# A change to a kernel

A Trainium2 kernel in raw Bass. Each change is traced through the code before it is run; then its result is given, and at the end why.

## The inputs

From the reference program:

~~~python
D_MODEL = 1024
BATCH = 1
SEQ = 128
DEPTH = 1
DEC_BATCH = 1
DEC_SEQ = 1024
PAST_LEN = 128
GRID_W = 64
ML_HEADS = 4
ML_DK = 128
ML_DV = 128
ML_WIDTH = ML_HEADS * ML_DV
HG_HEADS = 4
HG_DK = 128
HG_DV = 128
HG_WIDTH = HG_HEADS * HG_DV
AT_HEADS = 8
AT_KV_HEADS = 2
AT_GROUP = AT_HEADS // AT_KV_HEADS
AT_HD = 64
AT_WIDTH = AT_HEADS * AT_HD
N_BRANCH = 3
BRANCH_W = ML_WIDTH
FFN_HIDDEN = -(-8 * D_MODEL // (3 * 256)) * 256
CHUNK = 64
Q_BLOCK = 128
ROPE_THETA = 10000.0
EPS = 1e-6
IN_SIZES = (ML_HEADS * ML_DK, ML_HEADS * ML_DK, ML_WIDTH, ML_WIDTH, 2 * 2 * ML_HEADS,
            HG_HEADS * HG_DK, 2 * HG_HEADS * HG_DK, HG_WIDTH, HG_WIDTH,
            AT_HEADS * AT_HD, AT_KV_HEADS * AT_HD, AT_KV_HEADS * AT_HD, N_BRANCH * D_MODEL)
IN_COLS = 2 * ML_HEADS * ML_DK + 2 * ML_WIDTH + 4 * ML_HEADS + 3 * HG_HEADS * HG_DK + 2 * HG_WIDTH + (AT_HEADS + 2 * AT_KV_HEADS) * AT_HD + N_BRANCH * D_MODEL
~~~

The reference program's inputs, by name, type and shape:

~~~text
x_prompt: float32 [1, 128, 1024]
x_sample: float32 [1, 1024, 1024]
c: float32 [1, 1024]
cache_k: float32 [1, 1, 128, 2, 64]
cache_v: float32 [1, 1, 128, 2, 64]
state_ml_C: float32 [1, 1, 2, 4, 128, 128]
state_ml_n: float32 [1, 1, 2, 4, 128]
state_ml_m: float32 [1, 1, 2, 4]
state_hg_S: float32 [1, 1, 2, 4, 128, 128]
c_ctx: float32 [1024]
w_ada: float32 [1, 1024, 6144]
b_ada: float32 [1, 6144]
norm1_g: float32 [1, 1024]
norm2_g: float32 [1, 1024]
w_in: float32 [1, 1024, 8464]
ml_gate_b: float32 [1, 2, 2, 4]
ml_norm_g: float32 [1, 512]
hg_lb_logits: float32 [1, 2, 512]
hg_norm_g: float32 [1, 512]
q_norm_g: float32 [1, 64]
k_norm_g: float32 [1, 64]
w_branch: float32 [1, 3, 512, 1024]
w_out: float32 [1, 1024, 1024]
w_ffn_in: float32 [1, 1024, 5632]
w_ffn_out: float32 [1, 2816, 1024]
final_g: float32 [1024]
~~~

## The kernel

This version passes the check below. Parts that the changes do not touch are left out, as marked.

~~~python
from contextlib import ExitStack
import concourse.bass as bass
import numpy as np
from concourse import mybir
F32 = mybir.dt.float32
F32R = mybir.dt.float32r
I32 = mybir.dt.int32
BF16 = mybir.dt.bfloat16
ALU = mybir.AluOpType
ACT = mybir.ActivationFunctionType
AX = mybir.AxisListType
P = 128
D = 1024
KD = D // P
CTX, LAT = 128, 1024
T = CTX + LAT
NT = T // P
TH = T // 3
HT = T // 2
AW = HT + 64
# ... lines 21 to 28 left out
NP = NH // 2
# ... lines 30 to 44 left out
def three_passes(pe, out, lhs, rhs, first, last, onto=False):
    for n, (a, b) in enumerate(HL):
        mm = pe.matmul(out, lhs[a], rhs[b], start=first and n == 0, stop=last and n == 2, skip_group_check=onto)
    return mm
# ... lines 49 to 59 left out
    def sb(self, name, shape, dt=F32):
        return self.stack.enter_context(self.nc.sbuf_tensor(f"{self.tag}_{name}", shape, dt))
# ... lines 62 to 67 left out
class Chain:
    def __init__(self, eng, sem):
        self.eng, self.sem, self.n = eng, sem, 0
        self.i, self.per, self.base = None, 0, 0
    def __call__(self, ins):
        ins.then_inc(self.sem, 1)
        self.n += 1
        self.eng.wait_ge(self.sem, self.value())
# ... lines 76 to 92 left out
def columns(v, link, g, cols, n, done, lo=0, hi=KD):
    b0 = 24 * n
    cols = cols.rearrange("p (t v) -> p t v", v=2)
    shift, scale = slice(lo, hi), slice(KD + lo, KD + hi)
# ... lines 97 to 100 left out
    v.tensor_tensor(g.mod[:, 2 * n + 1, lo:hi, :], cols[:, shift, :], wide(g.vcol[:, b0 + lo:b0 + hi]), ALU.add).then_inc(done, 1)
def front(nc, g):
    io, ps = g.io, g.ps
# ... lines 104 to 108 left out
    with Phase(nc, "prj") as ph:
# ... lines 110 to 122 left out
        junk = stage[:, 1024:2048]
        mg = ph.sb("mg", [P, NT, 2, GR])
        rows = ph.sb("rows", [80, P])
        sig = ph.sb("sig", [P, 16])
        ss, ms, rstd, half = (ph.sb(n, [P, NT]) for n in ("ss", "ms", "rstd", "half"))
# ... lines 128 to 181 left out
        def _(sp):
# ... lines 183 to 196 left out
            for src in (io["b_ada"], io["norm1_g"], io["norm2_g"], io["c_ctx"], io["c"]):
                n = src.shape[0] // P
                sp.dma_start(rows[at:at + n, :], src.rearrange("(r c) -> r c", c=P)).then_inc(rows_in, 16)
# ... lines 200 to 213 left out
            for b in range(1, NB):
# ... lines 215 to 224 left out
                if b == 5:
# ... lines 226 to 236 left out
                    with nc.allow_non_contiguous_dma(reason="a few small columns"):
                        for d in range(2):
                            sp.dma_start(g.decay_dram[:, d, :], dec[32 * d:32 * d + HEADS, :]).then_inc(gout, 16)
                            sp.dma_start(g.outs["ml_m"][:, d:d + 1], ctx_m[32 * d:32 * d + HEADS, :]).then_inc(gout, 16)
# ... lines 241 to 247 left out
        def _(gp):
            gp.memset(g.ident[:], 0.0).then_inc(pool, 1)
            gp.memset(half[:], -0.5).then_inc(pool, 1)
# ... lines 251 to 255 left out
            for n, (t0, nt) in enumerate(GROUPS):
                gp.wait_ge(squared, t0 + nt)
                gp.tensor_scalar(ms[:, t0:t0 + nt], ss[:, t0:t0 + nt], 1.0 / D, EPS, ALU.mult, ALU.add).then_inc(pool, 1)
                gp.wait_ge(pool, 3 + n)
                gp.tensor_tensor(rstd[:, t0:t0 + nt], ms[:, t0:t0 + nt], half[:, t0:t0 + nt], ALU.pow).then_inc(rstd_done, 1)
# ... lines 261 to 266 left out
        def _(pe):
            def turn(n):
# ... lines 269 to 272 left out
                if gi_ == 2:
                    bank = 4 + n % 2
# ... lines 275 to 278 left out
                else:
                    bank = n % 4
# ... lines 281 to 300 left out
            def tile(b, i):
# ... lines 302 to 304 left out
                bank = n % 6
# ... lines 306 to 344 left out
            pe.transpose(VCOL, rows[:], g.ident[0:80, 0:80]).then_inc(vcol_mm, 1)
# ... lines 346 to 418 left out
        def _(act):
            def square(i):
                if i:
                    act.wait_ge(squared, i)
                act.activation(junk, xt[:, i, :], ACT.Square, accum_out=ss[:, i:i + 1]).then_inc(squared, 1)
# ... lines 424 to 427 left out
            def modulate(n, k):
# ... lines 429 to 437 left out
                act.activation(full[:, k, at], x, ACT.Identity,
                               bias=g.mod[:, 1, k, who:who + 1], scale=g.mod[:, 0, k, who:who + 1]).then_inc(h_full, 1)
# ... lines 440 to 447 left out
            def put_tok(b, i):
                n = NT * b + i
                slot = n % 6
                bank = BANK0[i] if b == 0 else (n - NT) % 6
# ... lines 452 to 461 left out
                act.activation(tst[slot][:, 0:width], ps[:, bank, 0:width], FN[b]).then_inc(t_ev, 1)
# ... lines 463 to 497 left out
            for b in range(1, TB):
                if b not in BLOCKS:
                    hi(b + 1)
                for i in range(NT):
# ... lines 502 to 504 left out
                    if b == 1 and i == 7:
                        act.wait_ge(absd, 1)
                        act.activation(cum, cum, ACT.Exp, scale=-1.0).then_inc(lns, 1)
# ... lines 508 to 529 left out
        def _(v):
# ... lines 531 to 538 left out
            def scale(n):
                t0, nt = GROUPS[n]
                v.wait_ge(rstd_done, n + 1)
                for i in range(t0, t0 + nt):
                    v.tensor_scalar(xt[:, i, :], xt[:, i, :], rstd[:, i:i + 1], None, ALU.mult).then_inc(xs_done, 1)
# ... lines 544 to 655 left out
class Fill:
    def __init__(self, nc, hs, g, rows):
        sb = lambda name, shape, dt=F32: hs.enter_context(nc.sbuf_tensor(f"fill_{name}", shape, dt))
# ... lines 659 to 674 left out
        self.hi, self.lo, self.mm, self.ev = (sem(n) for n in ("hi", "lo", "mm", "ev"))
        self.g, self.rows, self.count = g, rows, len(rows)
        self.tiles = self.count + 2
        self.at = {"PE": 0, "ACT": 0, "DVE": 0, "SP": 0}
        self.pending = None
    def _next(self, who, n, most):
        lo = self.at[who]
        self.at[who] = min(lo + n, most)
        return range(lo, self.at[who])
    def bank(self, u):
# ... lines 685 to 701 left out
    def half(self, pe, b):
# ... lines 703 to 727 left out
    def store(self, act, n):
        for u in self._next("ACT", n, 3 * self.count):
# ... lines 730 to 733 left out
            act.activation(self.stage[t], self.g.ps[:, self.bank(u), 0:TH], ACT.Copy).then_inc(self.ev, 1)
# ... lines 735 to 747 left out
def mlstm(nc, g):
    io, ps = g.io, g.ps
    V1 = DK + 1
    SC, TR, CA, CB, YT, CT = range(6)
    OUT = (4, 0, 4)
    with Phase(nc, "mls") as ph:
# ... lines 754 to 764 left out
        cols = ph.sb("cols", [P, NT, 4])
# ... lines 766 to 768 left out
        sq = ph.sb("sq", [P, 3, P])
        ss, ms, rstd, half = (ph.sb(n, [P, NT]) for n in ("ss", "ms", "rstd", "half"))
# ... lines 771 to 773 left out
        sem = {n: ph.sem(n) for n in ("const", "r6", "wsl", "mol", "mask", "misc", "cols", "dx", "wsx", "qw", "smm", "pw",
# ... lines 775 to 780 left out
        def _(sp):
            gate = lambda h, lo, hi: g.gate_dram[h, lo:hi, :].rearrange("r t -> (r t)")
            def early(h):
# ... lines 784 to 788 left out
                for dst, src in ((ub[s][:].rearrange("p d t -> p (d t)"), gate(h, 0, 2).partition_broadcast(P)),
# ... lines 790 to 794 left out
                    sp.dma_start(dst, src).then_inc(loaded[s], 16)
# ... lines 796 to 820 left out
        def _(gp):
            for s in range(2):
                gp.memset(va[s][:, :, DK:V1], 1.0).then_inc(sem["const"], 1)
            gp.memset(half[:], -0.5).then_inc(sem["const"], 1)
# ... lines 825 to 832 left out
            for h in range(HEADS):
# ... lines 834 to 836 left out
                for d in range(2):
                    gp.dma_start(g.outs["ml_s"][d, h * P:h * P + P, :], st[:, d, 0, :]).then_inc(sem["cout"], 16)
                gp.wait_ge(sem["ms"], h + 1)
                gp.tensor_tensor(rstd[:], ms[:], half[:], ALU.pow).then_inc(sem["rstd"], 1)
            gp.wait_ge(sem["cout"], 32 * HEADS)
        @block.tensor
        def _(pe):
# ... lines 844 to 868 left out
            def out(h, n):
# ... lines 870 to 872 left out
                for d in range(2):
                    for j in range(3):
                        t = 3 * n + j
                        c = slice(t * P, t * P + P)
                        to = ps[:, OUT[n] + d, j * V1:j * V1 + V1]
# ... lines 878 to 881 left out
            def work(h):
# ... lines 883 to 904 left out
                pe.wait_ge(sem["cols"], 3 * h + 2)
# ... lines 906 to 924 left out
        def _(act):
            def columns_of(h):
# ... lines 927 to 929 left out
                act.activation(acol[:], c6[:, :, 0:2], ACT.Copy).then_inc(sem["cols"], 1)
                act.activation(cols[:], c6[:, :, 2:6], ACT.Exp).then_inc(sem["cols"], 1)
# ... lines 932 to 934 left out
                act.activation(decb[s][:], decb[s][:], ACT.Exp).then_inc(sem["cols"], 1)
                act.wait_ge(sem["cols"], 3 * h + 1)
# ... lines 937 to 946 left out
            def work(h):
# ... lines 948 to 955 left out
                for n in groups:
# ... lines 957 to 959 left out
                    act.activation(sq[:], y[:, 3 * n:3 * n + 3, :], ACT.Square).then_inc(sem["sq"], 1)
# ... lines 961 to 963 left out
                act.activation(ms[:], ss[:], ACT.Copy, bias=EPS, scale=1.0 / DK).then_inc(sem["ms"], 1)
# ... lines 965 to 972 left out
                act.activation(yt[:].rearrange("p (a n) -> p a n", a=3), ps[:, CA:CA + 3, 0:TH], ACT.Copy,
                               scale=gn[s][:, 0:1]).then_inc(sem["yte"], 1)
# ... lines 975 to 985 left out
        def _(v):
            link = Chain(v, sem["dve"])
            QS = DK ** -0.5
            def work(h):
                s = h % 2
                for n in groups:
# ... lines 992 to 997 left out
                    if n == 0:
                        v.wait_ge(sem["cols"], 3 * h + 3)
# ... lines 1000 to 1037 left out
                for n in groups:
# ... lines 1039 to 1051 left out
                    v.wait_ge(sem["sq"], 3 * h + n + 1)
                    if h and n == 0:
                        v.wait_ge(sem["ms"], h)
                    v.tensor_reduce(ss[:, three], sq[:], AX.X, ALU.add).then_inc(sem["ss"], 1)
                fill.split(v, 2)
                v.wait_ge(sem["rstd"], h + 1)
# ... lines 1058 to 1065 left out
def hgrn(nc, g):
    io, ps = g.io, g.ps
    LEVELS = 8
    OUT = (4, 5, 6)
    with Phase(nc, "hgr") as ph:
# ... lines 1071 to 1082 left out
        sq = tot[1][:, 0, 0:TH].rearrange("p (j c) -> p j c", j=3)
        ss, ms, rstd, half = (ph.sb(n, [P, NT]) for n in ("ss", "ms", "rstd", "half"))
# ... lines 1085 to 1096 left out
        def _(sp):
            def load(h):
# ... lines 1099 to 1102 left out
                for dst, src in ((q[s][:], g.feat_dram[(h + R_HQ) * P:(h + R_HQ) * P + P, :]),
# ... lines 1104 to 1107 left out
                    sp.dma_start(dst, src).then_inc(loaded[s], 16)
# ... lines 1109 to 1129 left out
        def _(gp):
            gp.memset(half[:], -0.5).then_inc(sem["const"], 1)
            gp.memset(ad[:], 0.0).then_inc(sem["const"], 1)
            for h in range(HEADS):
# ... lines 1134 to 1138 left out
                for d in range(2):
                    gp.dma_start(g.outs["hg_s"][d, h * P:h * P + P, :], st[:, d, 0, :]).then_inc(sem["cout"], 16)
                for n in range(3):
                    three = slice(3 * n, 3 * n + 3)
                    gp.wait_ge(sem["ms"], 3 * h + n + 1)
                    gp.tensor_tensor(rstd[:, three], ms[:, three], half[:, three], ALU.pow).then_inc(sem["rstd"], 1)
            gp.wait_ge(sem["cout"], 32 * HEADS)
        @block.tensor
        def _(pe):
            def level(h, l, dirs=(0, 1)):
                s = h % 2
                for d in dirs:
                    bank = 2 * (l % 2) + d
# ... lines 1152 to 1171 left out
            def work(h):
# ... lines 1173 to 1191 left out
                for d in range(2):
# ... lines 1193 to 1198 left out
                    for t in range(NT):
                        bank, col = 2 + 2 * d + t // 5, t % 5 * 64
# ... lines 1201 to 1263 left out
        def _(act):
            def retain(h):
# ... lines 1266 to 1268 left out
                act.activation(kp[:], hf[:], ACT.Sigmoid, scale=-1.0).then_inc(sem["gates"], 1)
                act.activation(tot[0][:], hf[:], ACT.Sigmoid).then_inc(sem["gates"], 1)
            def work(h):
                s = h % 2
                fill.store(act, 5)
                for d in range(2):
                    act.wait_ge(sem["lmm"], 16 * h + 12 + d + 1)
                    kb, qb = far_order(d)
                    for half_ in range(2):
                        at, to = 64 * half_ + 32 * kb, 64 * half_ + 32 * qb
# ... lines 1279 to 1282 left out
                for d in range(2):
                    act.wait_ge(sem["lmm"], 16 * h + 14 + d + 1)
                    kb, qb = far_order(d)
                    rows, to = slice(64 * kb, 64 * kb + 64), slice(64 * qb, 64 * qb + 64)
# ... lines 1287 to 1303 left out
                for n in range(3):
                    act.wait_ge(sem["omm"], 3 * h + n + 1)
                    act.activation(sq.rearrange("p j c -> p (j c)"), ps[:, OUT[n], 0:TH], ACT.Square).then_inc(sem["sq"], 1)
                    act.wait_ge(sem["ss"], 3 * h + n + 1)
                    act.activation(ms[:, 3 * n:3 * n + 3], ss[:, 3 * n:3 * n + 3], ACT.Copy, bias=EPS, scale=1.0 / DK
                                   ).then_inc(sem["ms"], 1)
# ... lines 1310 to 1327 left out
        def _(v):
# ... lines 1329 to 1337 left out
            def work(h):
# ... lines 1339 to 1395 left out
                for n in range(3):
                    three = slice(3 * n, 3 * n + 3)
                    v.wait_ge(sem["sq"], 3 * h + n + 1)
                    if h:
                        v.wait_ge(sem["ms"], 3 * h - 2 + n)
                    v.tensor_reduce(ss[:, three], sq, AX.X, ALU.add).then_inc(sem["ss"], 1)
# ... lines 1402 to 1405 left out
                for n in range(3):
                    three = slice(3 * n, 3 * n + 3)
                    v.wait_ge(sem["rstd"], 3 * h + n + 1)
# ... lines 1409 to 1422 left out
def attention(nc, g):
    io, ps = g.io, g.ps
# ... lines 1425 to 1430 left out
    with Phase(nc, "att") as ph:
# ... lines 1432 to 1468 left out
        use = lambda i, k: 2 + 5 * i + k
        branch_unit = lambda u: (4 * (u // 12) + u % 4, u % 12 // 4)
        @block.sync
        def _(sp):
# ... lines 1473 to 1479 left out
            with nc.allow_non_contiguous_dma(reason="rows of 64 values"):
# ... lines 1481 to 1488 left out
                for kv in range(KV):
                    src = g.tok_dram[:, C_AV + kv * HD:C_AV + kv * HD + HD]
                    sp.dma_start(va[:, 0:8, kv, 0:HD], src[CTX:T, :].rearrange("(t p) v -> p t v", p=P)).then_inc(sem["kv"], 16)
                    sp.dma_start(va[:, 9, kv, 0:HD], src[0:CTX, :]).then_inc(sem["kv"], 16)
# ... lines 1493 to 1496 left out
            sp.dma_start(g.outs["k"], kn[:, 0].rearrange("p h d -> p (h d)")).then_inc(sem["kout"], 16)
            sp.dma_start(g.outs["v"], g.tok_dram[0:CTX, C_AV:C_AV + KV * HD]).then_inc(sem["kout"], 16)
# ... lines 1499 to 1509 left out
        def _(gp):
# ... lines 1511 to 1514 left out
            gp.tensor_tensor(krs[:], kms[:], khalf[:], ALU.pow).then_inc(sem["kpow"], 1)
            gp.wait_ge(sem["qd"], 3)
            gp.tensor_tensor(qrs[:], qms[:], khalf[:, 0:AH], ALU.pow).then_inc(sem["qpow"], 1)
            def rope(n):
                gp.wait_ge(sem["qd"], 4 * n + 4 + 3)
                gp.tensor_tensor(qrs[:], qms[:], khalf[:, 0:AH], ALU.pow).then_inc(sem["qpow"], 1)
# ... lines 1521 to 1543 left out
        def _(pe):
# ... lines 1545 to 1569 left out
            for part in range(2):
                rows = (P, H1)[part]
# ... lines 1572 to 1588 left out
            for c in range(AH):
                kv, at = c // G, slice(c % G * P, c % G * P + P)
# ... lines 1591 to 1620 left out
            def scores(n, kv, j):
                pe.wait_ge(sem["ex"], 9 * n + j + 1)
                out, at = ps[:, ST + j % 3, :], slice(j * P, j * P + P)
# ... lines 1624 to 1640 left out
            def group(i, kv, more):
# ... lines 1642 to 1644 left out
                if more:
                    if kv == 0:
                        pe.wait_ge(sem["part"], 2 * i + 2)
                    else:
                        pe.wait_ge(sem["part"], 2 * i + 3)
# ... lines 1650 to 1667 left out
            pe.wait_ge(sem["part"], 1)
# ... lines 1669 to 1684 left out
        def _(act):
# ... lines 1686 to 1697 left out
            def branch_hi(c):
                act.wait_ge(sem[f"b0y{c}"], 16)
                at = slice(c * TH, c * TH + TH)
# ... lines 1701 to 1711 left out
            for n in range(12):
                act.wait_ge(sem["ktm"], n + 1)
                part, kv, (t0, nt) = n // 6, n // 3 % 2, ((0, 4), (4, 4), (8, 2))[n % 3]
                rows = (P, H1)[part]
                act.activation(kt[part][0:rows, kv, t0 * P:(t0 + nt) * P], ps[0:rows, n % 6, 0:nt * P], ACT.Copy).then_inc(sem["kte"], 1)
# ... lines 1717 to 1722 left out
            for c in range(AH):
                act.activation(prc[:, c * P:c * P + P], ps[:, 4 + c // G, c % G * P:c % G * P + P], ACT.Exp,
                               bias=mxc[:, c:c + 1], scale=QS).then_inc(sem["cex"], 1)
# ... lines 1726 to 1743 left out
            def group(i, kv, more):
# ... lines 1745 to 1747 left out
                for j in range(NT):
                    act.wait_ge(sem["s2"], 9 * n + j + 1)
                    act.wait_ge(sem["pv"], 9 * n + j + 1)
                    act.activation(pt[j % 3][:], ps[:, ST + j % 3, :], ACT.Exp, scale=QS).then_inc(sem["ex"], 1)
# ... lines 1752 to 1783 left out
        def _(v):
# ... lines 1785 to 1790 left out
            def branch_lo(c):
                v.wait_ge(sem["b0yh"], c)
                at = slice(c * TH, c * TH + TH)
# ... lines 1794 to 1804 left out
            for c, (e, t) in enumerate(((0, 0), (1, 1), (0, 1), (1, 0))):
# ... lines 1806 to 1836 left out
            def norm_b(n, table):
                v.wait_ge(sem["qpow"], n + 1)
                if table is not None:
# ... lines 1840 to 1860 left out
            split(0, sem["part"])
            split(1, sem["part"])
# ... lines 1863 to 1867 left out
            heads = lambda bank: ps[:, bank, 0:G * H1].rearrange("p (a n) -> p a n", a=G)
# ... lines 1869 to 1894 left out
            def tile(i, more, more2):
                for kv in range(KV):
                    if more:
# ... lines 1898 to 1902 left out
                        split(kv, sem["part"])
# ... lines 1904 to 1921 left out
def branch_tile(pe, ps, t, ws, y, banks=None, thirds=range(3)):
    ws = [x.rearrange("p (k n) -> p k n", k=4) for x in ws]
    banks = banks or [3 * (t % 2) + c for c in range(3)]
    for c in thirds:
        for k in range(4):
            mm = three_passes(pe, ps[:, banks[c], 0:TH], [x[:, k, t % 4 * P:t % 4 * P + P] for x in ws],
# ... lines 1928 to 1930 left out
QS_ = tuple(slice(64 * lo, 64 * hi) for lo, hi in Q)
def tail(nc, g):
    io, ps = g.io, g.ps
    KB, NB = 4, 3
    KH = KD // 2
    BL = 512
    with Phase(nc, "tail") as ph:
# ... lines 1938 to 1947 left out
        part = [g.xf[:, 4 + i, :] for i in range(2)]
# ... lines 1949 to 1955 left out
        LOW, HIGH = slice(0, KH), slice(KH, KD)
# ... lines 1957 to 1969 left out
        slot = {n: freer[:, 5 * D + D * i:6 * D + D * i] for i, n in enumerate(EARLY)}
        slot_f = {n: free[:, 5 * D + D * i:6 * D + D * i] for i, n in enumerate(EARLY)}
        WT0 = 2 * KH * HT
        slot |= {n: flat_wt[:, WT0 + D * i:WT0 + D * i + D] for i, n in enumerate(LATE_W)}
        weight_hi_lo = {n: [x[:, BL * s:BL * s + BL] for s in range(2)] for n, x in slot.items()}
        sums = [g.zf[:, 8 * T + BL * n:8 * T + BL * n + BL] for n in range(4)]
        block_of = lambda x, n: x[:, BL * n:BL * n + BL]
# ... lines 1977 to 1995 left out
        t2_w = [x_flat[:, BL * p:BL * p + BL] for p in range(NP)]
        o_w = [[freer[:, 5 * D:6 * D], freer[:, 6 * D:7 * D]], [g.zb[:, 9 * D:10 * D], g.zb[:, 10 * D:11 * D]],
               [flat_wt[:, 0:D], flat_wt[:, D:2 * D]]]
        a_w = [[freer[:, 7 * D:7 * D + AW], freer[:, 7 * D + AW:7 * D + 2 * AW]],
               [freer[:, 8 * D + 256:8 * D + 256 + AW], flat_wt[:, WT0 + D:WT0 + D + AW]],
               [flat_wt[:, 2 * D:2 * D + AW], flat_wt[:, 2 * D + AW:2 * D + 2 * AW]]]
        p1 = [flat_wtf[:, 3328 + BL * r:3328 + BL * r + BL] for r in range(2)] + [g.hole[:, BL * r:BL * r + BL] for r in range(2)]
        p7 = [x_flat[:, BL * r:BL * r + BL] for r in range(4)]
        y = [free[:, D * r:D * r + D] for r in range(4)] + [x_flat[:, 2 * D + D * r:3 * D + D * r] for r in range(4)]
        y += [free[:, 4 * D:5 * D]]
        g2, g2p, fg = (x_flat[:, D * n:D * n + D] for n in (6, 7, 8))
        tmp, junk = flat_wtf[:, 7552:7552 + BL], free[:, 5 * D + BL:6 * D]
        CX = 8
# ... lines 2009 to 2014 stand in the diff
                return t2_w[p]
            return (wrow[p], wrow[NP + p], None, wrow[p][:, BL:D], wrow[p][:, 0:BL], wrow[NP + p][:, 0:BL],
                    wrow[NP + p][:, BL:D])[n]
        def raw_operand(u):
            return a_raw[u % 4] if u else a_first
        def loads_of(u):
            return sum(32 if i < 2 * NP else 16 for i in range(u % 4, u + 1, 4))
        def sums_of(u):
# ... lines 2023 to 2029 stand in the diff
        done_in = [ph.sem(f"done_in{i}") for i in range(2)]
        bg_in = [ph.sem(f"bg_in{i}") for i in range(4)]
        wo_in = [ph.sem(f"wo_in{i}") for i in range(4)]
        x_in = [ph.sem(f"x_in{i}") for i in range(2)]
# ... lines 2034 to 2049 left out
        p1_mm, p1_kept, ctx_mm, last_mm = (ph.sem(n) for n in ("p1_mm", "p1_kept", "ctx_mm", "last_mm"))
        took, scaled_y, added, c_in = (ph.sem(n) for n in ("took", "scaled_y", "added", "c_in"))
        ctx_in, low_in, high_in = (ph.sem(n) for n in ("ctx_in", "low_in", "high_in"))
        y_sq, y_mean, y_rstd, y_done = (ph.sem(n) for n in ("y_sq", "y_mean", "y_rstd", "y_done"))
        y_out = ph.sem("y_out")
        APART = (6, 7, 2)
        GATES = [(n, t) for t in range(4) for n in range(2)] + [(1, t) for t in range(4, 8)]
        GATES += [(2, t) for t in range(4)] + [(n, t) for t in range(4, 8) for n in (0, 2)]
        place = {x: i for i, x in enumerate(GATES)}
        def turn_in(i):
            return {2: 0}.get(i, i - 1)
# ... lines 2061 to 2066 stand in the diff
            def stored(i):
                if i >= 2:
                    sp.wait_ge(taken, place[0, i - 2] + 1)
                sp.dma_start(done[i % 2], g.b0_dram[i * P:i * P + P, :]).then_inc(done_in[i % 2], 16)
# ... lines 2071 to 2141 left out
            def operand(u):
                n, p = divmod(u, NP)
                at, k = PRODUCTS[n][0], k_in[u % 4]
# ... lines 2145 to 2147 left out
                    if p == NP - 1:
                        sp.wait_ge(a_out[n], 32 * NP)
                    r = (NP * (3, 5)[n] + p) * P
                    sp.dma_start(raw_operand(u)[:, 0, :], g.a_dram[r:r + P, 0:64]).then_inc(k, 16)
# ... lines 2152 to 2172 stand in the diff
                sp.wait_ge(a_out[e], 32 * NP - 32)
            weight_row(0)
            operand(0)
            weight_row(1)
# ... lines 2177 to 2188 left out
            for u in range(4, NU):
# ... lines 2190 to 2194 left out
                if u == 7:
                    sp.dma_start(g2p, g.gate_rows[0, D:2 * D].partition_broadcast(P)).then_inc(c_in, 16)
                    sp.dma_start(g2, g.gate_rows[1, D:2 * D].partition_broadcast(P)).then_inc(c_in, 16)
                    sp.dma_start(fg, io["final_g"].partition_broadcast(P)).then_inc(c_in, 16)
                if u == 10:
# ... lines 2200 to 2203 left out
                    residual_in(CX, ctx_in)
# ... lines 2205 to 2207 left out
                    sp.wait_ge(t_done, 4 * NP)
                if u in (37, 38, 39, 40):
                    residual_in(u - 33, high_in)
                if u == 42:
# ... lines 2212 to 2219 stand in the diff
            gp.memset(half[:], -0.5).then_inc(pool, 1)
            for n in range(8 * NB):
                if n >= 4:
                    gp.wait_ge(taken, n - 3)
                r = (8 * GATES[n][0] + GATES[n][1]) * P
                gp.dma_start(bg[n % 4], g.bg_dram[r:r + P, :]).then_inc(bg_in[n % 4], 16)
            for i in range(NT):
                gp.wait_ge(squared, i + 1)
                gp.tensor_scalar(ms[:, i:i + 1], ss[:, i:i + 1], 1.0 / D, EPS, ALU.mult, ALU.add).then_inc(pool, 1)
                gp.wait_ge(pool, i + 2)
                gp.tensor_tensor(rstd[:, i:i + 1], ms[:, i:i + 1], half[:], ALU.pow).then_inc(rstd_done, 1)
# ... lines 2231 to 2252 left out
            def inverse(i, early, late, n):
                gp.wait_ge(y_sq, late)
                gp.wait_ge(y_mean, early)
                gp.tensor_tensor(ms[:, i:i + 1], ms[:, i:i + 1], sq[:, n:n + 1], ALU.add).then_inc(pool, 1)
                gp.wait_ge(pool, NT + 1 + (1 if i == CX else i - 2 if i >= 4 else i + 6))
                gp.tensor_tensor(rstd[:, i:i + 1], ms[:, i:i + 1], half[:], ALU.pow).then_inc(y_rstd, 1)
            for p in range(NP):
                gp.wait_ge(k_lo, 2 * p + 1)
                low, up = wrow[p][:, 0:BL], wrow[p][:, BL:D]
                gp.tensor_tensor(low, up, low, ALU.subtract).then_inc(t_done, 1)
            for p in range(NP):
# ... lines 2264 to 2267 left out
                low, up, other = wrow[p][:, 0:BL], wrow[p][:, BL:D], wrow[r][:, BL:D]
                gp.tensor_tensor(t2_w[p], other, low, ALU.subtract).then_inc(t_done, 1)
                gp.tensor_tensor(up, other, up, ALU.subtract).then_inc(t_done, 1)
            inverse(CX, 1, 2, 2 * CX + 1)
            for p in range(NP):
                low = wrow[NP + p][:, 0:BL]
                gp.wait_ge(k_lo, 2 * (NP + p) + 1)
                gp.wait_ge(t_done, NP + 2 * p + 1)
# ... lines 2276 to 2283 stand in the diff
                act.wait_ge(y_in[k], 16)
                act.activation(ys[n][:, k, :], ys[n][:, KB + k, :].bitcast(F32), ACT.Copy).then_inc(y_hi, 1)
            def weight_hi(n, s):
                act.wait_ge(w_in[s], 16)
# ... lines 2288 to 2322 left out
            def square(i):
# ... lines 2324 to 2326 left out
                act.activation(xs[i % 2], x1[i % 2], ACT.Square, accum_out=ss[:, i:i + 1]).then_inc(squared, 1)
            def normed(i):
                act.wait_ge(rstd_done, i + 1)
                act.activation(xs[i % 2], x1[i % 2], ACT.Copy, scale=rstd[:, i:i + 1]).then_inc(xs_done, 1)
# ... lines 2331 to 2358 left out
            for i in range(2, NT - 1):
# ... lines 2360 to 2364 left out
                if i == 3:
                    act.wait_ge(f_in[0], 16)
                    ffn_hi(0, block_of(raw[0], A11))
                    for n, at in ((1, 2), (3, 3), (4, 1)):
                        act.wait_ge(f_sum, at)
                        ffn_hi(n, slot_f[n][:, BL:2 * BL])
# ... lines 2371 to 2420 left out
            def operand_hi(u):
                n, p = divmod(u, NP)
                e, wide_w, lo = u % 3, D if n < 2 else BL, 0 if n < 2 else 2
# ... lines 2424 to 2429 left out
                act.activation(o_w[e][0][:, 0:wide_w], raw_weight(u), ACT.Copy).then_inc(k_hi, 1)
                act.wait_ge(k_in[u % 4], loads_of(u))
                act.activation(in_units(a_w[e][0])[:, lo:, :], raw_operand(u)[:, lo:, :], ACT.Copy).then_inc(k_hi, 1)
# ... lines 2433 to 2435 left out
            def square_y(i, h, at, n, early=0):
                act.wait_ge(added, at)
                if n > 1:
                    act.wait_ge(y_sq, n - 1)
                act.activation(junk, y[i][:, BL * h:BL * h + BL], ACT.Square, scale=1.0 / 32.0,
                               accum_out=sq[:, 2 * i + h:2 * i + h + 1]).then_inc(y_sq, 1)
                if early:
                    act.wait_ge(y_sq, n)
                    act.activation(ms[:, i:i + 1], sq[:, 2 * i + h:2 * i + h + 1], ACT.Copy, bias=EPS).then_inc(y_mean, 1)
# ... lines 2445 to 2455 left out
            for u in range(2, NU):
# ... lines 2457 to 2462 left out
                if u == 26:
                    square_y(CX, 0, 1, 1, 1)
                if u == 27:
                    square_y(CX, 1, 2, 2)
                if 28 <= u < 32:
                    square_y(u - 28, 0, u - 28 + 3, u - 28 + 3, 1)
                if u in (60, 62, 64, 66):
                    r = (u - 60) // 2
# ... lines 2471 to 2478 stand in the diff
            def branch_lo(n, k):
                x = ys[n]
                v.wait_ge(y_hi, k + 1)
                v.tensor_tensor(x[:, KB + k, :], x[:, KB + k, :].bitcast(F32), x[:, k, :].bitcast(F32), ALU.subtract).then_inc(y_lo, 1)
# ... lines 2483 to 2493 left out
            for n in (1, 2):
                for t in range(8):
# ... lines 2496 to 2510 left out
                    to, by = (x.rearrange("p (a n) -> p a n", a=3) for x in (into if n == 1 and t >= 4 else part[t % 2], bg[m % 4]))
                    if n == 1 and t == 2:
                        v.tensor_tensor(to[:, 0:2], ps[:, APART[0]:APART[0] + 2, 0:TH], by[:, 0:2], ALU.mult)
                        v.tensor_tensor(to[:, 2], ps[:, APART[2], 0:TH], by[:, 2], ALU.mult).then_inc(taken, 1)
                    else:
                        v.tensor_tensor(to, ps[:, 3 * (t % 2):3 * (t % 2) + 3, 0:TH], by, ALU.mult).then_inc(taken, 1)
# ... lines 2517 to 2519 left out
                    if n == 1 and t < 4:
                        link(v.tensor_tensor(into, into, part[t % 2], ALU.add))
                    if n == 2:
                        v.tensor_tensor(into, into, part[t % 2], ALU.add).then_inc(summed, 1)
# ... lines 2524 to 2551 left out
            def modulated(i):
# ... lines 2553 to 2559 left out
                v.tensor_tensor(x, ps[:, 4 + 2 * (i % 2):6 + 2 * (i % 2), :].rearrange("p a (k n) -> p (a k) n", n=P),
                                by(2, slice(0, KD)), ALU.mult).then_inc(scaled, 1)
# ... lines 2562 to 2623 left out
            def weights_first():
                r = raw[0]
                v.wait_ge(f_in[0], 16)
                v.tensor_tensor(slot_f[4][:, BL:2 * BL], block_of(r, A21), block_of(r, A22), ALU.add).then_inc(f_sum, 1)
                v.wait_ge(f_sum, 1)
                v.tensor_tensor(slot_f[1][:, BL:2 * BL], slot_f[4][:, BL:2 * BL], block_of(r, A11), ALU.subtract).then_inc(f_sum, 1)
                v.tensor_tensor(slot_f[3][:, BL:2 * BL], block_of(r, A11), block_of(r, A21), ALU.subtract).then_inc(f_sum, 1)
                v.wait_ge(f_sum, 3)
                ffn_lo(0, block_of(r, A11), 1)
                for n, at in ((1, 2), (3, 3), (4, 4)):
                    ffn_lo(n, slot_f[n][:, BL:2 * BL], at)
# ... lines 2635 to 2691 left out
            def operand_lo(u):
                n = u // NP
                e, wide_w, lo = u % 3, D if n < 2 else BL, 0 if n < 2 else 2
                v.wait_ge(k_hi, 2 * u + 1)
                v.tensor_tensor(o_w[e][1][:, 0:wide_w], raw_weight(u), o_w[e][0][:, 0:wide_w].bitcast(F32), ALU.subtract).then_inc(k_lo, 1)
# ... lines 2697 to 2699 left out
                v.tensor_tensor(in_units(a_w[e][1])[:, lo:, :], raw_operand(u)[:, lo:, :], in_units(a_w[e][0])[:, lo:, :].bitcast(F32),
                                ALU.subtract).then_inc(k_lo, 1)
            def gate_in(i, h, src, by, at, n, bank=True):
                v.tensor_tensor(tmp, src, by[:, BL * h:BL * h + BL], ALU.mult).then_inc(took if bank else scaled_y, 1)
                v.wait_ge(took if bank else scaled_y, at)
                part = y[i][:, BL * h:BL * h + BL]
                v.tensor_tensor(part, part, tmp, ALU.add).then_inc(added, 1)
                v.wait_ge(added, n)
            def norm(i, at):
                v.wait_ge(y_rstd, at)
                v.scalar_tensor_tensor(out=y[i], in0=y[i], scalar=rstd[:, i:i + 1], in1=fg,
                                       op0=ALU.mult, op1=ALU.mult).then_inc(y_done, 1)
# ... lines 2712 to 2749 left out
            for u in range(2, NU):
                operand_lo(u)
                if u == 23:
# ... lines 2753 to 2755 left out
                    for c in range(2):
                        gate_in(CX, c, ps[:, 6 + c, :], g2p, c + 1, c + 1)
                if 24 <= u < 28:
# ... lines 2759 to 2761 left out
                    gate_in(r, 0, ps[:, X[r], :], g2, 3 + r, 3 + r)
                if u == 32:
                    norm(CX, 1)
                if u in (35, 36):
                    v.wait_ge(k_mm, 3 * NP)
                    v.wait_ge(p1_kept, 4)
                    for r in (2 * u - 70, 2 * u - 69):
                        v.tensor_tensor(p1[r], p1[r], ps[:, Y[r], :], ALU.add).then_inc(took, 1)
                if 37 <= u < 41:
                    r = u - 37
                    v.wait_ge(took, 10)
                    gate_in(r, 1, p1[r], g2, r + 1, 7 + r, False)
                if u in (46, 47):
                    v.wait_ge(k_mm, 4 * NP)
                    v.wait_ge(t_done, 4 * NP)
                    for r in (2 * u - 92, 2 * u - 91):
                        v.tensor_tensor(p7[r], p1[r], ps[:, X[r], :], ALU.add).then_inc(took, 1)
                if 48 <= u < 52:
                    r = u - 48
                    v.wait_ge(high_in, 128)
                    gate_in(4 + r, 0, p1[r], g2, 5 + r, 11 + r, False)
                if u in (57, 59, 61, 63):
                    r = (u - 57) // 2
                    v.wait_ge(k_mm, 5 * NP)
                    v.wait_ge(took, 14)
                    v.tensor_tensor(p7[r], p7[r], ps[:, Y[r], :], ALU.add).then_inc(took, 1)
                    v.wait_ge(took, 15 + r)
                    gate_in(4 + r, 1, p7[r], g2, 9 + r, 15 + r, False)
                if 68 <= u < 72:
                    r = u - 68
                    v.wait_ge(k_mm, 6 * NP)
                    gate_in(4 + r, 0, ps[:, X[r], :], g2, 19 + r, 19 + r)
                if u >= 73:
                    norm(u - 69, u - 71)
# ... lines 2796 to 2807 stand in the diff
        def _(pe):
            for m in range(16):
                n, t, s = 1 + m // 8, m % 8, m % 8 // 4
                if n == 2 and t == 0:
# ... lines 2812 to 2833 left out
            def out(i, k):
                for n in range(2):
                    ins = three_passes(pe, ps[:, 2 * (i % 2) + n, :], [x[:, k, i * P:i * P + P] for x in h],
# ... lines 2837 to 2857 left out
            def product(n, q):
# ... lines 2859 to 2861 left out
                for k in range(KH):
                    ins = three_passes(pe, ps[:, BANK[n][q], 0:width(q)], [x[:, k, :] for x in ws],
# ... lines 2864 to 2889 left out
                        else:
                            pe.wait_ge(FREED[n], 2 * j + q - 1)
                        product(n, q)
            with pe.Fori(0, 10) as i:
# ... lines 2894 to 2903 stand in the diff
                    ins = rows(u, -1, u == 0, u == 2 * NP - 1, False, 6 + c, BL * c)
                return ins
            FREE_X = {1: (p1_kept, 1), 2: None, 3: (took, 3), 4: (took, 7), 5: (took, 11), 6: (took, 15)}
            def unit(u):
                n, p = divmod(u, NP)
                onto = PRODUCTS[n][2]
# ... lines 2910 to 2917 left out
                for r in range(4):
# ... lines 2919 to 2921 left out
                    if u == 2 * NP and r >= 2:
                        pe.wait_ge(took, r - 1)
                    ins = rows(u, r, p == 0 and not onto, p == NP - 1, onto)
# ... lines 2925 to 2927 left out
                    if u == 0:
                        pe.wait_ge(x_done, 2 * NH)
                        pe.wait_ge(c_done, 2 * NH - 1)
                    ins = context(u)
# ... lines 2932 to 2942 stand in the diff
def build(nc, io, outs):
    with ExitStack() as stack:
        g = Core()
        g.io, g.outs = io, outs
# ... lines 2947 to 2957 left out
        sb = lambda n, s, d=F32: stack.enter_context(nc.sbuf_tensor(n, s, d))
        g.ps = stack.enter_context(nc.psum_tensor("ps", [P, 8, 512], F32))
# ... lines 2960 to 3000 left out
def lay_out(i):
    w_in = np.asarray(i["w_in"])[0]
    o = {}
    at = {}
# ... lines 3005 to 3007 left out
        at[name] = w_in[:, pos:pos + n]
# ... lines 3009 to 3012 left out
    last = np.concatenate([at["ak"], at["av"], at["mg"]], axis=1)
    feat = np.concatenate([at["mq"], at["mk"], at["hq"], at["hf"]], axis=1)
    o["w_tok"] = np.ascontiguousarray(wt)
    o["w_tok_last"] = units(last, TLAST)[0]
# ... lines 3017 to 3064 left out
def kernel(**inputs):
# ... lines 3066 to 3071 left out
    outs = {name: nc.dram_tensor(f"out_{name}", shape, F32, kind="ExternalOutput").ap() for name, shape in OUTS}
    build(nc, io, outs)
    r = run_bass_kernel_spmd(nc, [arrays], core_ids=[0]).results[0]
    y_prompt, y_sample, k, v, ml_s, ml_m, hg_s = (np.asarray(r[f"out_{name}"]) for name, _ in OUTS)
    kv = (1, 1, CTX, KV, HD)
    ml_s = ml_s.reshape(1, 1, 2, HEADS, DK, DK + 1)
    return (y_prompt[None], y_sample[None], k.reshape(kv), v.reshape(kv), np.ascontiguousarray(ml_s[..., :DK]),
            np.ascontiguousarray(ml_s[..., DK]), np.ascontiguousarray(ml_m.T)[None, None],
            hg_s.reshape(1, 1, 2, HEADS, DK, DK))
~~~

## The check

Each version is built for the chip and then run in the instruction-level simulator with its race detector on. The run must end, and the outputs must be finite and agree with the reference within bounds. A version can fail by a data race, a semaphore race, a deadlock, NaN or inf, wrong values, a read of memory that it has not written, or a refusal by the build. The simulator fills memory that was never written with NaN and refuses most reads of bytes that still belong to an earlier tile.

## Change 1, to the kernel above

~~~diff
--- before.py
+++ after.py
@@ -2009,6 +2009,7 @@
         X, Y = (0, 1, 2, 3), (4, 5, 6, 7)
         PRODUCTS = ((0, X, False), (2, X, True), (1, Y, False), (3, X, False), (4, Y, False), (5, X, True), (6, Y, True))
         NU = 7 * NP
+        ENDS = (slice(0, BL // 2), slice(BL // 2, BL))
         def raw_weight(u):
             n, p = divmod(u, NP)
             if n == 2:
@@ -2023,7 +2024,7 @@
             n, p = divmod(u, NP)
             return {2: NP + 2 * p + 1, 3: NP + 2 * p + 2, 4: p + 1, 5: 3 * NP + p + 1}.get(n, 0)
         ss, ms, rstd = (ph.sb(n, [P, NT]) for n in ("ss", "ms", "rstd"))
-        sq = ph.sb("sq", [P, 2 * NT])
+        sq = ph.sb("sq", [P, 2 * NT + 1])
         half = ph.sb("half", [P, 1])
         y_in = [ph.sem(f"y_in{k}") for k in range(KB)]
         w_in = [ph.sem(f"w_in{i}") for i in range(2)]
@@ -2061,6 +2062,16 @@
         def first_index(n, q):
             return 7 * q + n + 1
         FIRST_LO = {0: 1, 1: 2, 2: 5, 3: 3, 4: 4, 5: 6, 6: 7}
+        def rows_of(i):
+            if i == CX:
+                return 0, 64
+            v = 1 + 2 * (i % 4)
+            return v * P + 64 * (i // 4), (v + 1) * P + 64 * (i // 4)
+        def put_rows(eng, i, at, n):
+            r, to = rows_of(i)[n], 64 * (1 - n if i == CX else n)
+            eng.wait_ge(y_done, at)
+            dst = g.outs["y_prompt"][r:r + 64, :] if i == CX else g.outs["y_sample"][r - CTX:r - CTX + 64, :]
+            eng.dma_start(dst, y[i][to:to + 64, :]).then_inc(y_out, 16)
         block = ph.block()
         @block.sync
         def _(sp):
@@ -2152,21 +2163,13 @@
                 lo = 1 if n < 2 else 2
                 r = (NP * at + p) * P
                 sp.dma_start(raw_operand(u)[:, lo:, :], in_units(g.a_dram[r:r + P, 64 * lo - 64:HT])).then_inc(k, 16)
-            def rows_of(i):
-                if i == CX:
-                    return 0, 64
-                v = 1 + 2 * (i % 4)
-                return v * P + 64 * (i // 4), (v + 1) * P + 64 * (i // 4)
             def residual_in(i, sem):
                 for n, r in enumerate(rows_of(i)):
                     at = 64 * (1 - n if i == CX else n)
                     sp.dma_start(y[i][at:at + 64, :], g.x1_dram[r:r + 64, :]).then_inc(sem, 16)
             def put_y(i, at):
-                sp.wait_ge(y_done, at)
-                for n, r in enumerate(rows_of(i)):
-                    to = 64 * (1 - n if i == CX else n)
-                    dst = g.outs["y_prompt"][r:r + 64, :] if i == CX else g.outs["y_sample"][r - CTX:r - CTX + 64, :]
-                    sp.dma_start(dst, y[i][to:to + 64, :]).then_inc(y_out, 16)
+                for n in range(2):
+                    put_rows(sp, i, at, n)
             sp.wait_ge(f_lo, 7 * L + 6)
             sp.wait_ge(mm, 14 * L + 2)
             for e in range(2):
@@ -2212,8 +2215,9 @@
                     put_y(CX, 1)
             for i in (4, 5, 6, 7):
                 put_y(i, i - 2)
-            for i in range(4):
+            for i in range(3):
                 put_y(i, i + 6)
+            put_rows(sp, 3, 9, 0)
             sp.wait_ge(y_out, 32 * NT)
         @block.gpsimd
         def _(gp):
@@ -2276,8 +2280,15 @@
                 gp.tensor_tensor(low, low, t2_w[p], ALU.subtract).then_inc(t_done, 1)
             for r in range(4):
                 inverse(4 + r, 6 + r, 11 + r, 2 * (4 + r))
-            for r in range(4):
+            for r in range(3):
                 inverse(r, 2 + r, 15 + r, 2 * r + 1)
+            gp.wait_ge(y_sq, 18)
+            gp.tensor_tensor(ms[:, 3:4], ms[:, 3:4], sq[:, 7:8], ALU.add).then_inc(pool, 1)
+            gp.wait_ge(y_sq, 19)
+            gp.wait_ge(pool, NT + 10)
+            gp.tensor_tensor(ms[:, 3:4], ms[:, 3:4], sq[:, 2 * NT:2 * NT + 1], ALU.add).then_inc(pool, 1)
+            gp.wait_ge(pool, NT + 11)
+            gp.tensor_tensor(rstd[:, 3:4], ms[:, 3:4], half[:], ALU.pow).then_inc(y_rstd, 1)
         @block.scalar
         def _(act):
             def branch_hi(n, k):
@@ -2471,8 +2482,16 @@
                     square_y(4 + r, 1, 15 + r, 7 + r, 1)
                 if 70 <= u < 74:
                     square_y(u - 66, 0, u - 70 + 19, u - 70 + 11)
-            for r in range(4):
+            for r in range(3):
                 square_y(r, 1, 23 + r, 15 + r)
+            for c in range(2):
+                act.wait_ge(added, 26 + c)
+                act.wait_ge(y_sq, 17 + c)
+                n = (7, 2 * NT)[c]
+                act.activation(junk[:, ENDS[c]], y[3][:, BL:D][:, ENDS[c]], ACT.Square, scale=1.0 / 32.0,
+                               accum_out=sq[:, n:n + 1]).then_inc(y_sq, 1)
+            put_rows(act, 3, 9, 1)
+            act.wait_ge(y_out, 32 * NT)
         @block.vector
         def _(v):
             link = Chain(v, dve)
@@ -2796,12 +2815,19 @@
             def last(r):
                 v.wait_ge(last_mm, r + 1)
                 gate_in(r, 1, ps[:, Y[r], :], g2, 23 + r, 23 + r)
+            def last_part(c):
+                part = y[3][:, BL:D][:, ENDS[c]]
+                v.wait_ge(last_mm, 4 + c)
+                v.tensor_tensor(tmp[:, ENDS[c]], ps[:, Y[3], ENDS[c]], g2[:, BL:D][:, ENDS[c]], ALU.mult).then_inc(took, 1)
+                v.wait_ge(took, 26 + c)
+                v.tensor_tensor(part, part, tmp[:, ENDS[c]], ALU.add).then_inc(added, 1)
             last(0)
             last(1)
             norm(0, 6)
             last(2)
+            last_part(0)
+            last_part(1)
             norm(1, 7)
-            last(3)
             norm(2, 8)
             norm(3, 9)
         @block.tensor
@@ -2894,10 +2920,10 @@
                 for s in range(2):
                     step(2 * i + 1 + s)
             step(L)
-            def rows(u, r, start=False, stop=False, onto=False, bank=None, cols=0):
+            def rows(u, r, start=False, stop=False, onto=False, bank=None, cols=0, part=slice(0, BL)):
                 e, lo = u % 3, 128 + 128 * r
-                return three_passes(pe, ps[:, PRODUCTS[u // NP][1][r] if bank is None else bank, :],
-                                    [x[:, lo:lo + P] for x in a_w[e]], [x[:, cols:cols + BL] for x in o_w[e]],
+                return three_passes(pe, ps[:, PRODUCTS[u // NP][1][r] if bank is None else bank, part],
+                                    [x[:, lo:lo + P] for x in a_w[e]], [x[:, cols:cols + BL][:, part] for x in o_w[e]],
                                     start, stop, onto)
             def context(u):
                 for c in range(2):
@@ -2932,11 +2958,15 @@
                 ins.then_inc(k_mm, 1)
             for u in range(NU - 3):
                 unit(u)
-            for r in range(4):
+            for r in range(3):
                 for u in range(NU - 3, NU):
                     if r == 0:
                         pe.wait_ge(k_lo, 2 * u + 2)
                     ins = rows(u, r, False, u == NU - 1, True)
+                ins.then_inc(last_mm, 1)
+            for part in ENDS:
+                for u in range(NU - 3, NU):
+                    ins = rows(u, 3, False, u == NU - 1, True, part=part)
                 ins.then_inc(last_mm, 1)
 OUTS = [("y_prompt", [CTX, D]), ("y_sample", [LAT, D]), ("k", [CTX, KV * HD]), ("v", [CTX, KV * HD]),
         ("ml_s", [2, HEADS * P, DK + 1]), ("ml_m", [HEADS, 2]), ("hg_s", [2, HEADS * P, DK])]
~~~

### Trace

1. The hunks, in order.
- `ENDS`: two column halves of a bank, 0:256 and 256:512.
- `sq` grows to `[P, 19]`; column 18 is new.
- `rows_of` moves out; `put_rows(eng, i, at, n)` waits on `y_done` and issues one DMA on `y_out`.
- SP: `put_y` calls `put_rows` twice.
- SP end: `put_y` for i = 0..2, then `put_rows(sp, 3, 9, 0)`.
- GpSimd: `inverse` for r = 0..2, then two adds into `ms[:, 3:4]` and a pow; semaphores `y_sq`, `pool`, `y_rstd`.
- ScalarE: two half squares of `y[3][:, BL:D]` into `sq[:, 7]` and `sq[:, 18]`; one output DMA; a final `y_out` wait.
- VectorE: `last_part(c)` reads `ps[:, Y[3], ENDS[c]]`, uses `tmp`, `took`, `added`, `last_mm`; `last(3)` is gone.
- TensorE: `rows` takes `part`.
- TensorE end: r = 3 is split by `ENDS`, each half incrementing `last_mm`.

2. TensorE end loop by hand. D = 1024, BL = 512. The value of NP is not printed, but `FREE_X` and the tests `u >= 73` with `norm(u - 69, u - 71)` for i = 4..7 give NU = 77 and NP = 11. The last units are u = 74, 75, 76, with u // 11 = 6 and `PRODUCTS[6] = (6, Y, True)`. So r = 0, 1, 2 write banks 4, 5, 6 and raise `last_mm` to 1, 2, 3. Then `part = 0:256` issues 9 matmuls into `ps[:, 7, 0:256]` and raises `last_mm` to 4. `part = 256:512` issues 9 matmuls into `ps[:, 7, 256:512]` and raises it to 5. No `pe.wait_ge` stands between the two parts.

3. Accumulation bits. Both parts pass `start=False`, so `start=first and n == 0` is false and nothing clears bank 7. Each column receives the same nine products as before, added onto what units up to 73 left there. The operand slice `x[:, 0:512][:, part]` is 256 wide, matching the output. The sums are right if undisturbed.

4. Does VectorE read bank 7 while TensorE writes it? `last_part(0)` has `v.wait_ge(last_mm, 4 + c)`, value 4, then `v.tensor_tensor(tmp[:, ENDS[c]], ps[:, Y[3], ENDS[c]], ...)` reads `ps[:, 7, 0:256]` on all 128 partitions. Value 4 arrives when the first part completes. The second part's matmuls follow directly in the TensorE queue and write `ps[:, 7, 256:512]`, also on all 128 partitions. Candidate orderings:
- TensorE waits on nothing from VectorE between the two parts; the printed loop over `ENDS` holds only matmuls and `then_inc(last_mm, 1)`.
- VectorE's earlier waits are `last_mm` 1, 2, 3, `took`, `added`, and `y_rstd` 6 in `norm(0, 6)`. That last one derives from `added` 23, hence `last_mm` 1, and carries no knowledge of value 5.
- The wait for 5 comes only in `last_part(1)`, after the read.

The Trainium skill, page "PSUM — Partial Sum Buffer", states that two different engines on one bank and quadrant at once collide even at disjoint columns, and that guarding has to be by bank, not by address. The passing code kept this: `last(r)` read bank `Y[r]` while TensorE had moved to another bank. Here the read of columns 0:256 and the writes of columns 256:512 of bank 7 are unordered on every schedule: a PSUM bank conflict.

5. `took` and `added` counts. Before the end `took` is 22 (2 + 4 + 4 + 4 + 4 + 4) and `added` is 22. `last(0..2)` bring both to 25, each ending in `v.wait_ge(added, n)`. `last_part(0)` raises `took` to 26 and waits for 26; `last_part(1)` raises it to 27 and waits for 27. `added` reaches 26 and 27. One increment is outstanding at each wait, so the values are unambiguous.

6. `tmp` reuse. `last(2)` ends with `v.wait_ge(added, 25)`, so its read of `tmp` is complete before `last_part(0)` writes `tmp[:, 0:256]`. `last_part(1)` writes `tmp[:, 256:512]`, disjoint from what the add of part 0 reads. The dropped trailing `added` wait therefore guards nothing missing; the later reader `norm(3, 9)` is examined in step 8.

7. ScalarE. `square_y(r, 1, 23 + r, 15 + r)` for r = 0..2 leave `y_sq` at 17. For c = 0: `added` 26, `y_sq` 17, write `junk[:, 0:256]` and `sq[:, 7]`, count 18. For c = 1: `added` 27, `y_sq` 18, write `junk[:, 256:512]` and `sq[:, 18]`, count 19. `added` 26 could be met only by part 0's add, since part 1's add comes later on the same in-order VectorE queue and sits behind the `took` 27 wait. While ScalarE reads `y[3][:, 512:768]`, VectorE writes `y[3][:, 768:1024]`: separate SBUF bytes. Column 18 is inside `[P, 19]` and is written by `accum_out` before GpSimd reads it under `y_sq` 19.

8. GpSimd. `pool` starts at 1 + 9 = NT + 1 = 10. `inverse(CX)` makes 11, i = 4..7 make 12..15, i = 0..2 make 16..18, which agrees with `NT + 1 + (i + 6)`. The first new add makes 19 = NT + 10, the second 20 = NT + 11; both waits match. The removed `inverse(3, 5, 18, 7)` carried `gp.wait_ge(y_mean, 5)`, which guarded ScalarE's write of `ms[:, 3:4]`. `inverse(7, 9, 14, 14)` already waited for `y_mean` 9 on this engine, which covers it. `y_rstd` ends at 9. `norm(3, 9)` waits for 9, which follows `y_sq` 19 and `added` 27, so its in-place write of `y[3]` comes after both adds and both squares.

9. Cycles. VectorE now runs both parts before `norm(1, 7)`. `y_rstd` 7 needs `y_sq` 16, which needs `added` 24, given by `last(1)`. `y_rstd` 8 needs `added` 25. ScalarE's `y_done` 9 wait comes after its last square. Every wait points backward, so the run can finish.

10. Output DMAs. SP issues 2 + 8 + 6 + 1 = 17 and ScalarE 1, so 18 × 16 = 288 = 32 × NT. Both engines wait for the full total only. For i = 3, `rows_of` gives 896 and 1024: `y_sample` rows 768:832 from partitions 0:64, and 896:960 from 64:128, as before. The Trainium skill, page "DMA: Bandwidth & Descriptors", names ACT as a valid hardware-descriptor issuer for plain copies. `y_done` 9 is raised by the ninth `norm`, and `put_rows` waits for it on each engine.

11. Weighing. Counts, indices, operands and the DMA totals close, and the build has nothing new to refuse. The open finding is step 4: VectorE's read of `ps[:, 7, 0:256]` under `last_mm` 4 has no ordering against TensorE's writes to `ps[:, 7, 256:512]`. The remaining chance of a pass is a schedule in which VectorE arrives late and a detector that goes by actual overlap. The forecast is a data race, as a conflict on PSUM bank 7.

Verdict before the run: it fails with a data race (chance of passing: 15 in 100).

### Result

The version failed with a data race.

~~~text
PsumBankConflict: PSUM bank conflict (core 0): DVE READ(ps) and the earlier PE WRITE(ps) both use PSUM bank 7, partitions 0-31, and nothing orders them: the earlier instruction is PE instruction #14700 and engine DVE is only synchronized with PE instructions through #14691.
Prior Instruction I-19260 :  PE Matmult out=[dt.float32@ps_set+3840:[[4096, 128], [1, 256]]] in=[dt.float32r@zb_set+9472:[[11392, 128], [1, 256]], dt.float32r@wt_set+6144:[[8192, 128], [1, 128]]] start_tensor_calc=False stop_tensor_calc=True tile_size=(128, 128) tile_position=(0, 0)  update:S[tail_last_mm]++1
Current Instruction I-16139 : DVE TensorTensor wait:S[tail_last_mm]>=4 out=[dt.float32@wtf_set+7552:[[8192, 128], [1, 256]]] in=[dt.float32@ps_set+3584:[[4096, 128], [1, 256]], dt.float32@xf_set+6656:[[9216, 128], [1, 256]]] op=AluOpType.mult  update:S[tail_took]++1
~~~

## Trying a fix

Step 4 found this fault. PE #14700 writes columns 256:512 of bank 7, while the DVE read under `tail_last_mm` 4 is synchronized only through #14691, nine matmuls earlier. A repair can order the first half's read after all of row 3's matmuls.

~~~diff
--- before.py
+++ after.py
@@ -2818,5 +2818,5 @@
             def last_part(c):
                 part = y[3][:, BL:D][:, ENDS[c]]
-                v.wait_ge(last_mm, 4 + c)
+                v.wait_ge(last_mm, 5)
                 v.tensor_tensor(tmp[:, ENDS[c]], ps[:, Y[3], ENDS[c]], g2[:, BL:D][:, ENDS[c]], ALU.mult).then_inc(took, 1)
                 v.wait_ge(took, 26 + c)
~~~

TensorE raises `last_mm` to exactly 5, and the fifth increment sits on its last matmul, so both reads of bank 7 follow every write there. TensorE waits on nothing from `last_part`, so no cycle arises. The halves still split the gating, squares and output DMAs. The remaining risk is a fault hidden behind the conflict, perhaps in the `added` 26 and 27 counts; consecutive VectorE increments already serve such waits in `weights_first`, so it weighs little. Chance of passing: 92 in 100.

The patched version passed the check.

The run confirms that one wait value, 5 for both halves, ends the conflict; the patched version was not run on a chip. The patch cures the fault and adds no order beyond what the shared bank needs. It gives up the overlap of part 0's read with part 1's matmuls, so the column split on TensorE no longer serves an early read. The split of the gating, adds and squares by column halves stays. The sentence before the run that has the halves split the output DMAs too is wrong: those DMAs move 64 rows each, all 1024 columns wide, were already two per row tile before the change, and wait for `y_done` 9; the change only moved the second one of `y[3]` to ScalarE. No other printed place needs mending.

## Why change 1 failed

The deciding rule is in the Trainium skill, page "PSUM — Partial Sum Buffer": two engines on one bank and quadrant collide even at disjoint columns, so the guard goes by bank. In the original kernel each `last_mm` increment closed a whole bank; after the first three TensorE moved to another bank, and after the fourth it had no matmul left.

A chip would be harmed whenever the two accesses overlap in time: that page reports error status 1004 and, mostly, wrong data for the colliding reader.

The trace in hindsight. Step 4 decided it, and it holds.

Step 2 derived NP = 11 and NU = 77 without the printed value; the message confirms bank 7 and nine matmuls in the second part. Step 3 took the earlier contents of bank 7 from `unit`, whose lines are partly left out. The doubt in step 11 about a detector that goes by actual overlap is settled: the message objects because "nothing orders them".

The counts of steps 5, 7, 8 and 10 are unchanged in the patched version, and its pass agrees with them. No second fault showed.

To carry over. When a matmul output is split by columns so that VectorE or ScalarE can start on the first part early, work out the bank and partitions of each part. If the parts share a bank and quadrant, the reader's wait value has to cover the last TensorE write to that bank, not only the write of its own columns, or TensorE has to wait for the reader before it writes the bank again.
